# A change to a kernel

A Trainium2 kernel in raw Bass. Each change is traced through the code before it is run; then its result is given, and at the end why.

## The inputs

From the reference program:

~~~python
D_MODEL = 1024
BATCH = 1
SEQ = 512
DEPTH = 2
DEC_BATCH = 1
DEC_SEQ = 64
PAST_LEN = 256
CHUNK = 64
MLA_HEADS = 8
MLA_Q_RANK = 384
MLA_KV_RANK = 256
MLA_NOPE = 64
MLA_ROPE = 32
MLA_V = 64
MLA_SCALE = (MLA_NOPE + MLA_ROPE) ** -0.5
RET_HEADS = 4
RET_DK = 64
RET_DV = 128
BAND_HEADS = 8
BAND_HD = 64
BAND_PREV_CHUNKS = 8
BAND_WINDOW = BAND_PREV_CHUNKS * CHUNK
MAX_REL = 128
MEM_LEN = 256
MEM_HEADS = 4
MEM_HD = 128
D_FF = 4 * D_MODEL
N_BRANCH = 3
ROPE_THETA = 10000.0
EPS = 1e-6
Q_BLOCK = 128
NEG_INF = -1e30
IN_SIZES = (MLA_Q_RANK, MLA_KV_RANK, MLA_ROPE,
            RET_HEADS * RET_DK, RET_HEADS * RET_DK, RET_HEADS * RET_DV, RET_HEADS * RET_DV,
            BAND_HEADS * BAND_HD, BAND_HEADS * BAND_HD, BAND_HEADS * BAND_HD,
            N_BRANCH * D_MODEL)
IN_WIDTH = sum(IN_SIZES)
kernel_name = 'hybrid_mla_retention_band_stream_step'
~~~

The reference program's inputs, by name, type and shape:

~~~text
x_prompt: float32 [1, 512, 1024]
x_sample: float32 [1, 64, 1024]
cache_mla_ckv: float32 [2, 1, 256, 256]
cache_mla_kpe: float32 [2, 1, 256, 32]
state_ret: float32 [2, 1, 4, 64, 128]
cache_band_k: float32 [2, 1, 256, 8, 64]
cache_band_v: float32 [2, 1, 256, 8, 64]
cache_mem_k: float32 [2, 1, 256, 4, 128]
cache_mem_v: float32 [2, 1, 256, 4, 128]
mem_prompt: float32 [1, 256, 1024]
g_pre_mix: float32 [2, 1024]
w_in: float32 [2, 1024, 6816]
g_mla_q: float32 [2, 384]
w_mla_uq: float32 [2, 384, 8, 96]
g_mla_kv: float32 [2, 256]
w_mla_ukv: float32 [2, 256, 8, 128]
g_ret_gn: float32 [2, 512]
band_rel_bias: float32 [2, 8, 257]
w_br_a: float32 [2, 512, 1024]
w_br_b: float32 [2, 512, 1024]
w_br_c: float32 [2, 512, 1024]
b_gate: float32 [2, 3072]
w_out: float32 [2, 1024, 1024]
g_post_mix: float32 [2, 1024]
g_pre_mem: float32 [2, 1024]
g_mem: float32 [2, 1024]
w_mem_q: float32 [2, 1024, 4, 128]
w_mem_k: float32 [2, 1024, 4, 128]
w_mem_v: float32 [2, 1024, 4, 128]
w_mem_o: float32 [2, 4, 128, 1024]
g_post_mem: float32 [2, 1024]
g_pre_ff: float32 [2, 1024]
w_up: float32 [2, 1024, 4096]
w_down: float32 [2, 4096, 1024]
g_post_ff: float32 [2, 1024]
~~~

## The kernel

This version passes the check below. Parts that the changes do not touch are left out, as marked.

~~~python
from contextlib import ExitStack
import numpy as np
import concourse.bass as bass
from concourse import mybir
F32 = mybir.dt.float32
F32R = mybir.dt.float32r
ALU = mybir.AluOpType
ACT = mybir.ActivationFunctionType
AX_X = mybir.AxisListType.X
P = 128
DEPTH = 2
D = 1024
SEQ, DEC, PAST, MEM = 512, 64, 256, 256
NT = SEQ + DEC
HALF = NT // 2
KEYS = NT + PAST
KT = D // P
MLA_HEADS, NOPE, ROPE, MLA_V = 8, 64, 32, 64
QK = NOPE + ROPE
QR, CR = 384 // P, 256 // P
RET_HEADS, RET_DK, RET_DV = 4, 64, 128
BAND_HEADS, BAND_HD = 8, 64
MEM_HEADS, MEM_HD = 4, 128
# ... lines 24 to 50 left out
for _n, _w in (("ident", P), ("ones", P), ("rot_ret", P), ("rot_pe", P), ("first", P), ("neg", P),
# ... lines 52 to 56 left out
Q_TILES = [(i * P, P, [(0, (i + 1) * P)], [(j * P, P, j) for j in range(i + 1)]) for i in range(SEQ // P)]
Q_TILES.append((SEQ, DEC, [(NT, PAST), (SEQ, DEC)], [(0, P, 4), (P, P, 5), (2 * P, DEC, 6)]))
MEM_TILES = [(i * P, P, [(0, MEM)], [(0, P, 0), (P, P, 1)]) for i in range(SEQ // P)]
MEM_TILES.append((SEQ, DEC, [(MEM, MEM)], [(0, P, 2), (P, P, 3)]))
NQ = len(Q_TILES)
V_TOKENS = [(i * P, P, i) for i in range(SEQ // P)]
# ... lines 63 to 68 stand in the diff
GATES = 3 * KT + RET_HEADS
REQS = 25
READY = 27
STORES = 2 + 2 * 2 + 2 * (BAND_HEADS // 2) + 2 * MEM_HEADS
PHASES = 4
def build(nc, x_in, mem_in, w_in, ckv_in, kpe_in, state_in, bandk_in, bandv_in, memk_in, memv_in,
          bias_in, gain_in, const_in, rope_in, y_out, ckv_out, kpe_out, retp_out, rets_out,
          bandk_out, bandv_out, memk_out, memv_out):
    with ExitStack() as ctx:
# ... lines 78 to 83 left out
        def tiles(ap, k):
            return ap.rearrange("p (k n) -> p k n", k=k)
# ... lines 86 to 88 left out
        rstd = sb("rstd", NT)
# ... lines 90 to 94 left out
        bias_sb = sb("bias", 2 * 512)
# ... lines 96 to 98 left out
        small = sb("small", 16)
# ... lines 100 to 103 left out
        X, M = tiles(x_sb[:, :], KT), tiles(m_sb[:, :], KT)
        TMP, Q, K = tiles(tmp_sb[:, :], 2), tiles(q_sb[:, :], 2), tiles(k_sb[:, :], 2)
        V = v_sb[:, :].rearrange("p (s t n) -> p s t n", s=2, t=7)
        PROB, BIAS = tiles(prob_sb[:, :], 2), tiles(bias_sb[:, :], 2)
        COS, SIN = cs_sb[:, 0:NT], cs_sb[:, NT:2 * NT]
        SQ = Q
        vT = tmp_sb[:, 0:KEYS]
# ... lines 111 to 120 left out
        U_HL = region(U0, KT, NT), region(U0 + KT * NT, KT, NT)
        O_HL = region(O0, OT, NT), region(O0 + OT * NT, OT, NT)
        ZQ_HL = region(Z0 - 0, QR, NT), region(Z0 + QR * NT, QR, NT)
        CKV_HL = region(Z0 + 2 * QR * NT, CR, KEYS), region(Z0 + 2 * QR * NT + CR * KEYS, CR, KEYS)
        H_HL = region(O0, KT, NT), region(Z0, KT, NT)
        MEM_HL = region(Z0, KT, MEM), region(Z0 + KT * MEM, KT, MEM)
        job_ps = [bank(f"job{i}", 2) for i in range(2)]
        score_ps = [bank(f"score{i}", 1) for i in range(2)]
        turn_ps = bank("turn", 1)
        out_ps = bank("outp", 1)
        def halves(ap):
            return ap.rearrange("p (b n) -> p b n", b=2)
        def job_halves(s, p0=0, p1=P):
            return halves(job_ps[s][p0:p1, :])[:, :, 0:HALF]
        def cst(name, i=0, w=1, p0=0, p1=P):
            return const[p0:p1, CONST[name] + i:CONST[name] + i + w]
# ... lines 137 to 142 left out
        job_done, job_free, gate_done = sem("job_done"), sem("job_free"), sem("gate_done")
# ... lines 144 to 146 left out
        score_done, negmax, exp_done, probs = sem("score_done"), sem("negmax"), sem("exp_done"), sem("probs")
# ... lines 148 to 150 left out
        kv_loaded = [sem(f"kv_loaded{i}") for i in range(2)]
# ... lines 152 to 158 left out
        def _(pe):
# ... lines 160 to 163 left out
            with pe.Fori(0, DEPTH) as l:
                n = dict(job=0, unit=0, freed=0, gate=0, sq=0, squ=0, ready=0, item=0)
                at = dict(job=0, unit=0)
                owner = [("job_free", -2), ("job_free", -1)]
                def slot(freed_by="dve"):
                    s = n["job"] % 2
                    who, i = owner[s]
                    if who == "job_free":
                        pe.wait_ge(job_free, l * DVE_FREED + at["job"] + i + 3)
# ... lines 173 to 182 left out
                def evicted():
                    pe.wait_ge(job_free, l * DVE_FREED + at["job"] + n["freed"] + 2)
# ... lines 185 to 189 left out
                def unit():
                    pe.wait_ge(lo_done, l * UNITS + at["unit"] + n["unit"] + 3)
                    s = n["unit"] % RING
                    n["unit"] += 1
                    return s
                def project(s, kt, hl, at_col=0, step=P, m=P, pieces=HALVES, each_ready=False, freed_by="dve",
                            k0=0):
                    ps = slot(freed_by)
                    for k in range(kt):
                        if each_ready and k % 2 == 0:
                            wait_ready()
                        c = at_col + k * step
                        for w, x in ((WHI, hl[0]), (WHI, hl[1]), (WLO, hl[0])):
                            for po, nn, so in pieces:
                                mm = pe.matmul(ps[0:m, po:po + nn], w[:, s, c:c + m], x[:, k, so:so + nn],
                                               start=(k == 0 and w is WHI and x is hl[0]),
                                               stop=(k == kt - 1 and w is WLO))
                    mm.then_inc(job_done, 1)
                def plain(lhsT, rhs, m=P, pieces=HALVES):
                    ps = slot()
                    for po, nn, so in pieces:
                        mm = pe.matmul(ps[0:m, po:po + nn], lhsT, rhs[:, so:so + nn], start=True, stop=True)
                    mm.then_inc(job_done, 1)
# ... lines 213 to 223 left out
                def turn_values(toks):
                    evicted()
                    ps = slot()
                    for c, w, t in toks:
                        o = (t // 4) * 512 + (t % 4) * P
                        mm = pe.transpose(ps[0:w, o:o + P], vT[:, c:c + w], IDENT)
                    mm.then_inc(job_done, 1)
                def scores(i, head):
                    qs, q0, kr, mask, tile = head["q"], head["rows"][0], head["rows"], head["mask"], head["tiles"]
                    t0, nq, segs, _ = tile[i]
                    it = n["item"]
                    s = it % 2
                    pe.wait_ge(probs, l * ITEMS + it + 1)
                    if nq < P:
                        settle()
                    o = 0
                    for c, w in segs:
                        msk = mask and nq == P
                        mm = pe.matmul(score_ps[s][0:nq, o:o + w], Q[kr[0]:kr[1], qs, t0:t0 + nq],
                                       K[kr[0]:kr[1], head["k"], c:c + w], start=True, stop=not msk)
                        if msk:
                            mm = pe.matmul(score_ps[s][0:nq, w - P:w], cst("first", 0, P, 0, 1),
                                           cst("neg", 0, P, 0, 1), start=False, stop=True)
# ... lines 247 to 253 stand in the diff
                    if nq < P:
                        settle()
                    for j, (c, w, _) in enumerate(kts):
# ... lines 257 to 262 stand in the diff
                    for j, (c, w, t) in enumerate(kts):
# ... lines 264 to 283 stand in the diff
                        for e in range(2):
                            project(unit(), KT, U_HL, freed_by="act")
                        s = unit()
                        for e in range(2):
                            project(s, OT, O_HL, at_col=e * OT * P)
                stat(KT)
                for i in range(QR + CR + 1):
                    project(unit(), KT, U_HL, each_ready=(i == 0))
                stat(QR)
                stat(CR)
# ... lines 294 to 312 stand in the diff
                    project(unit(), KT, U_HL)
                    evicted()
                    plain(cst("rot_ret", 0, P), Q[:, 0])
                    plain(cst("rot_ret", 0, P), K[:, 0])
                    evicted()
                    ps = slot()
                    for c, w, t in V_TOKENS + [(SEQ, DEC, 4)]:
                        mm = pe.transpose(ps[0:w, t * P:(t + 1) * P], K[:, 0, c:c + w], IDENT)
                    mm.then_inc(job_done, 1)
                    for j in range(2):
                        r0, r1 = j * RET_DK, (j + 1) * RET_DK
                        project(unit(), KT, U_HL)
                        turn_values(V_TOKENS + [(SEQ, DEC, 4)])
# ... lines 326 to 338 left out
                        for c, w, t in V_TOKENS + [(SEQ, DEC, 4)]:
                            cross = t > 0
                            mm = pe.matmul(ps[:, t * P:t * P + w], V[:, 0, t, :], prob_sb[:, t * P:t * P + w],
# ... lines 342 to 347 left out
                        evicted()
                        plain(ONES, TMP[:, 0])
                        wait_ready()
                        plain(ONES, TMP[:, 0])
                        project(unit(), KT, U_HL)
# ... lines 353 to 387 stand in the diff
                        project(s, OT, O_HL, at_col=e * OT * P)
                stat(KT)
                stat(KT)
                for _ in range(4):
                    wait_ready()
                settle()
                with pe.Fori(0, FF_CHUNKS) as c:
                    at["job"], at["unit"] = c * (2 * KT), c * (2 * KT)
                    for e in range(KT):
                        project(unit(), KT, U_HL)
                    for e in range(KT):
                        if e == 0:
                            evicted()
# ... lines 401 to 413 left out
        def _(pool):
# ... lines 415 to 425 left out
        def _(act):
# ... lines 427 to 429 left out
            def hi(g, turn, u):
                act.wait_ge(raw_loaded[u % RAW], (turn + u // RAW + 1) * 16)
# ... lines 432 to 441 left out
            with act.Fori(0, DEPTH) as l:
                n = dict(job=0, unit=0, gate=0, squ=0, sq=0, ask=0, item=0)
                at = dict(job=0, unit=0)
                def place():
                    u = n["unit"]
                    act.wait_ge(job_done, l * JOBS + at["job"] + n["job"] + 1)
                    hi(None, l * (UNITS // RAW) + at["unit_raw"], u + 3)
                    act.wait_ge(lo_done, l * UNITS + at["unit"] + u + 2 + 1 + 2)
                    load(l * UNITS + at["unit"] + (u + 4), u + 4)
                    n["unit"] += 1
# ... lines 452 to 455 left out
                def squares(src, kt, w=NT):
                    asked()
                    for k in range(kt):
# ... lines 459 to 461 left out
                        act.activation(SQ[:, k % 2, 0:w], src(k), ACT.Square).then_inc(sq_ready, 1)
                    n["job"] += 1
                    root(rstd[:, 0:w])
                def root(ap):
                    asked()
                    act.activation(ap, ap, ACT.Sqrt).then_inc(act_done, 1)
                def exps(i, head):
                    it = n["item"]
# ... lines 470 to 489 stand in the diff
                        place()
                        n["job"] += 1
                        act.wait_ge(job_done, l * JOBS + n["job"] + 1)
                        act.activation(halves(TMP[:, e % 2]), job_halves((n["job"] - 1) % 2), ACT.Sigmoid,
                                       bias=g_col("b_gate", b * KT + e)).then_inc(gate_done, 1)
                        n["gate"] += 1
                        if e % 2:
                            place()
                            n["job"] += 2
                squares(lambda k: X[:, k], KT)
                for _ in range(U_MLA_IN):
                    place()
                    n["job"] += 1
# ... lines 503 to 515 stand in the diff
                    n["job"] += 1
                    place()
                    n["job"] += 1 + 2 + 1
                    for j in range(2):
                        place()
                        n["job"] += 5
                        n["job"] += 2
                        root(rstd[:, :])
                        place()
                        n["job"] += 1
                        act.wait_ge(job_done, l * JOBS + n["job"] + 1)
                        act.activation(halves(TMP[:, 0]), job_halves((n["job"] - 1) % 2), ACT.Sigmoid)\
# ... lines 528 to 542 stand in the diff
                    n["job"] += 1
# ... lines 544 to 560 stand in the diff
                squares(lambda k: M[:, k], KT)
                squares(lambda k: X[:, k], KT)
                with act.Fori(0, FF_CHUNKS) as c:
                    at["job"], at["unit"], at["unit_raw"] = c * (2 * KT), c * (2 * KT), c * (2 * KT // RAW)
                    for _ in range(2 * KT):
                        place()
                        n["job"] += 1
                at["job"] = at["unit"] = at["unit_raw"] = 0
                n["unit"] += (FF_CHUNKS - 1) * 2 * KT
# ... lines 570 to 572 left out
                for _ in range(SPARE):
# ... lines 574 to 578 left out
        def _(dve):
            v = nc.vector
            dve.sem_inc(job_free, 2)
# ... lines 582 to 589 left out
            with dve.Fori(0, DEPTH) as l:
                n = dict(job=0, freed=0, gate=0, ready=0, ask=0, done=0, item=0, store=0)
                at = dict(job=0)
                def job():
                    n["job"] += 1
                    dve.wait_ge(job_done, l * JOBS + at["job"] + n["job"] + 1)
                    return (n["job"] - 1) % 2
                def skip():
                    n["job"] += 1
                def free(ins):
                    n["freed"] += 1
                    ins.then_inc(job_free, 1)
# ... lines 602 to 614 left out
                def copy_job(dst, p0=0, p1=P):
                    s = job()
                    free(v.tensor_copy(halves(dst), job_halves(s, p0, p1)))
                def store(ins=None):
                    n["store"] += 1
                    dve.drain()
                    dve.sem_inc(store_asked, 1)
                def wait_stores():
                    dve.wait_ge(stored, (l * STORES + n["store"]) * 16)
                def inv_root(scale, w=NT):
                    s = job()
                    if w == NT:
                        dst, src = halves(rstd[:, :]), job_halves(s)
                    else:
                        dst, src = rstd[:, 0:w], job_ps[s][:, 0:w]
# ... lines 630 to 673 left out
                def maxima(i, head):
                    it = n["item"]
                    s = it % 2
                    t0, nq, segs, _ = head["tiles"][i]
                    w = sum(x[1] for x in segs)
                    dve.wait_ge(score_done, l * ITEMS + it + 1)
                    src = score_ps[s][0:nq, 0:w]
                    if head["bias"] is not None:
                        h = head["bias"]
                        if i == 0:
                            dve.wait_ge(b_loaded[h % 2], (l * 4 + h // 2 + 1) * 16)
                        b0 = 512 - w if nq == P else P
                        v.scalar_tensor_tensor(out=PROB[0:nq, s, 0:w], in0=src, scalar=BAND_HD ** -0.5,
# ... lines 687 to 698 stand in the diff
                    dve.wait_ge(exp_done, l * ITEMS + it + 1)
                    v.reciprocal(small[0:nq, s * 4 + 3:s * 4 + 4], small[0:nq, s * 4 + 2:s * 4 + 3])
# ... lines 701 to 706 stand in the diff
                    part = [k for k in kts if k[1] < P]
                    a = probT[:, 0:len(full) * P].rearrange("p (k n) -> p k n", n=P)[:, :, 0:nq]
                    b = turn_ps[:, 0:len(full) * P].rearrange("p (k n) -> p k n", n=P)[:, :, 0:nq]
                    ins = v.tensor_copy(a, b)
                    for k in part:
# ... lines 712 to 732 stand in the diff
                        if e % 2 == 0:
                            skip()
                            skip()
                        s = job()
                        n["gate"] += 1
                        dve.wait_ge(gate_done, l * GATES + n["gate"])
                        if first:
                            free(v.tensor_tensor(halves(M[:, e]), job_halves(s), halves(TMP[:, e % 2]), ALU.mult))
                        else:
                            v.tensor_tensor(halves(TMP[:, e % 2]), job_halves(s), halves(TMP[:, e % 2]), ALU.mult)
                            dve.drain()
                            free(v.tensor_tensor(M[:, e], M[:, e], TMP[:, e % 2], ALU.add))
# ... lines 745 to 767 left out
                z = Z0 + 2 * QR * NT
                split(m_sb[:, QR * NT:QR * NT + CR * KEYS], arena[:, z:z + CR * KEYS],
                      arena[:, z + CR * KEYS:z + 2 * CR * KEYS])
                dve.drain()
                s = job()
                free(v.tensor_tensor(halves(rstd[NOPE:QK, :]), job_halves(s, NOPE, QK), halves(SIN[NOPE:QK, :]),
                                     ALU.mult))
                v.tensor_tensor(TMP[NOPE:QK, 0], TMP[NOPE:QK, 0], COS[NOPE:QK, :], ALU.mult)
                dve.drain()
                for b in range(2):
                    ins = v.tensor_tensor(K[NOPE:QK, b, 0:NT], TMP[NOPE:QK, 0], rstd[NOPE:QK, :], ALU.add)
                is_ready(ins)
# ... lines 780 to 812 stand in the diff
                branch(True)
                dve.wait_ge(r_loaded, (l + 1) * 16 * RET_LOADS)
                v.memset(V[DEC:P, 0, 4, :], 0.0)
                v.memset(prob_sb[DEC:P, 512:512 + DEC], 0.0)
                for p in range(RET_HEADS // 2):
                    copy_job(Q[:, 0])
                    copy_job(K[:, 0, 0:NT])
                    dve.drain()
                    s = job()
                    v.tensor_tensor(halves(rstd[:, :]), job_halves(s), halves(SIN), ALU.mult)
                    v.tensor_tensor(Q[:, 0], Q[:, 0], COS, ALU.mult)
                    dve.drain()
                    free(v.tensor_tensor(Q[:, 0], Q[:, 0], rstd[:, :], ALU.add))
# ... lines 826 to 847 left out
                    for j in range(2):
# ... lines 849 to 863 left out
                        for t in range(1, 4):
                            dve.drain()
                            v.scalar_tensor_tensor(out=ST[r0:r1, t, :], in0=ST[r0:r1, t - 1, :], scalar=gp,
                                                   in1=job_ps[s][r0:r1, t * P:(t + 1) * P], op0=ALU.mult, op1=ALU.add)
                        free(v.scalar_tensor_tensor(out=ST[r0:r1, 5, :], in0=ST[r0:r1, 4, :], scalar=gs,
                                                    in1=job_ps[s][r0:r1, 512:512 + P], op0=ALU.mult, op1=ALU.add))
                        is_ready(v.tensor_copy(small[:, 12:13], small[:, 13:14]))
                        s = job()
                        v.tensor_copy(TMP[:, 0, 0:SEQ], job_ps[s][:, 0:SEQ])
                        free(v.tensor_copy(TMP[:, 0, SEQ:NT], job_ps[s][:, 512:512 + DEC]))
                        dve.drain()
                        s = job()
                        free(v.scalar_tensor_tensor(out=halves(TMP[:, 1]), in0=job_halves(s), scalar=-1.0 / RET_DV,
                                                    in1=halves(TMP[:, 0]), op0=ALU.mult, op1=ALU.add))
                        dve.drain()
                        is_ready(v.tensor_tensor(TMP[:, 0], TMP[:, 1], TMP[:, 1], ALU.mult))
# ... lines 880 to 888 stand in the diff
                        v.tensor_tensor(TMP[:, 1], TMP[:, 1], TMP[:, 0], ALU.mult)
                        dve.drain()
                        split(TMP[:, 1], O_HL[0][:, h], O_HL[1][:, h])
                        dve.drain()
                    store()
                    store()
                is_ready(v.tensor_copy(small[:, 12:13], small[:, 13:14]))
                dve.drain()
# ... lines 897 to 918 stand in the diff
                branch(False)
                dve.drain()
                for k in range(0, KT, 2):
                    is_ready(split(M[:, k:k + 2], U_HL[0][:, k:k + 2], U_HL[1][:, k:k + 2]))
                for k in range(KT):
                    copy_job(M[:, k])
# ... lines 925 to 928 left out
                dve.sem_inc(settled[1], 1)
                squares_may_start()
                inv_root(1.0 / D, MEM)
                norm_split(lambda k: M[:, k, 0:MEM], "mem", KT, MEM_HL, MEM, each=False)
# ... lines 933 to 954 stand in the diff
                post_norm("post_mem")
                squares_may_start()
                inv_root(1.0 / D)
                norm_split(lambda k: X[:, k], "pre_ff", KT, U_HL)
                v.memset(m_sb[:, :], 0.0)
                dve.drain()
                with dve.Fori(0, FF_CHUNKS) as c:
                    at["job"] = c * (2 * KT)
                    for e in range(KT):
                        s = job()
                        v.tensor_scalar(halves(TMP[:, e % 2]), job_halves(s), 0.0, None, ALU.max)
# ... lines 966 to 984 left out
        def _(sp):
# ... lines 986 to 990 left out
            with sp.Fori(0, DEPTH) as l:
                n = dict(store=0)
                def store(dst, src):
                    n["store"] += 1
                    sp.wait_ge(store_asked, l * STORES + n["store"])
                    sp.dma_start(dst, src).then_inc(stored, 16)
# ... lines 997 to 1017 left out
                def load_band(p):
                    sp.dma_start(K[:, p % 2, NT:KEYS], bandk_in[bass.ds(l, 1), p].rearrange("a p n -> p (a n)"))\
                        .then_inc(kv_loaded[p % 2], 16)
                    sp.dma_start(V[:, p % 2, 4:6, :], bandv_in[bass.ds(l, 1), p].rearrange("a p t n -> p (a t) n"))\
                        .then_inc(kv_loaded[p % 2], 16)
# ... lines 1023 to 1025 left out
                for p in range(BAND_HEADS // 2):
                    store(bandk_out[bass.ds(l, 1), p].rearrange("a p n -> p (a n)"), K[:, p % 2, 0:NT])
                    store(bandv_out[bass.ds(l, 1), p].rearrange("a p n -> p (a n)"), vT[:, 0:NT])
                    for h in (2 * p, 2 * p + 1):
                        if h + 2 < BAND_HEADS:
                            sp.wait_ge(out_free, l * ITEMS + I_BAND + (h + 1) * NQ + 1)
# ... lines 1032 to 1034 left out
                def load_mem(h):
                    sp.dma_start(K[:, h % 2, MEM:2 * MEM], memk_in[bass.ds(l, 1), h].rearrange("a p n -> p (a n)"))\
                        .then_inc(kv_loaded[h % 2], 16)
                    sp.dma_start(V[:, h % 2, 2:4, :], memv_in[bass.ds(l, 1), h].rearrange("a p t n -> p (a t) n"))\
                        .then_inc(kv_loaded[h % 2], 16)
# ... lines 1040 to 1043 left out
                sp.dma_start(M[:, :, 0:MEM], mem_in).then_inc(mem_loaded, 16)
                for h in range(MEM_HEADS):
                    store(memk_out[bass.ds(l, 1), h].rearrange("a p n -> p (a n)"), K[:, h % 2, 0:MEM])
                    store(memv_out[bass.ds(l, 1), h].rearrange("a p n -> p (a n)"), vT[:, 0:MEM])
                    if h + 2 < MEM_HEADS:
                        sp.wait_ge(out_free, l * ITEMS + I_MEM + (h + 1) * NQ + 1)
# ... lines 1050 to 1059 left out
def counted(**n):
    want = dict(job=JOBS, unit=UNITS, freed=DVE_FREED, gate=GATES, ready=READY, ask=REQS, item=ITEMS, done=ROOTS,
                store=STORES)
# ... lines 1063 to 1110 left out
def kernel(**inputs):
# ... lines 1112 to 1119 left out
    def add(*parts):
# ... lines 1121 to 1123 left out
    off = np.concatenate([[0], np.cumsum(sizes)])
# ... lines 1125 to 1165 left out
        for _ in range(SPARE):
            units.append(np.zeros((P, D), np.float32))
        assert len(units) == (l + 1) * UNITS
    for _ in range(LEAD):
# ... lines 1170 to 1177 left out
    bias = a["band_rel_bias"][:, :, np.clip(rel, -128, 128) + 128].astype(np.float32)
# ... lines 1179 to 1183 left out
    ins = dict(
# ... lines 1185 to 1191 left out
        bias=bias, gain=gains, const=consts, rope=rope)
# ... lines 1193 to 1212 left out
    cut = lambda t: (np.ascontiguousarray(t[:, None, :SEQ]), np.ascontiguousarray(t[:, None, SEQ:]))
# ... lines 1214 to 1216 left out
~~~

## The check

Each version is built for the chip and then run in the instruction-level simulator with its race detector on. The run must end, and the outputs must be finite and agree with the reference within bounds. A version can fail by a data race, a semaphore race, a deadlock, NaN or inf, wrong values, a read of memory that it has not written, or a refusal by the build. The simulator fills memory that was never written with NaN and refuses most reads of bytes that still belong to an earlier tile.

## Change 1, to the kernel above

~~~diff
--- before.py
+++ after.py
@@ -63,6 +63,16 @@
 ITEMS = (MLA_HEADS + BAND_HEADS + MEM_HEADS) * NQ
 I_BAND = MLA_HEADS * NQ
 I_MEM = I_BAND + BAND_HEADS * NQ
+def plan(groups, per_group, offsets):
+    at = {}
+    for g in range(1, groups):
+        for step, off in enumerate(offsets):
+            assert off < per_group - 2
+            at.setdefault(max(0, (g - 1) * per_group + off), []).append((g, step))
+    return at
+PLAN_MLA = plan(MLA_HEADS, NQ, (-1, 0, 1, 2))
+PLAN_BAND = plan(BAND_HEADS // 2, 2 * NQ, (1, 3, 5, 7))
+PLAN_MEM = plan(MEM_HEADS, NQ, (-1, 0, 1, 2))
 HALVES = [(0, HALF, 0), (512, HALF, HALF)]
 JOBS = 258
 DVE_FREED = JOBS - 3 * KT
@@ -247,7 +257,7 @@
                         o += w
                     mm.then_inc(score_done, 1)
                     n["item"] += 1
-                def turn_and_sum(it, i, head):
+                def turn(it, i, head):
                     t0, nq, _, kts = head["tiles"][i]
                     pe.wait_ge(probs, l * ITEMS + it + 3)
                     pe.wait_ge(turned, l * ITEMS + it + 1)
@@ -257,6 +267,8 @@
                         mm = pe.transpose(turn_ps[0:w, j * P:j * P + nq], PROB[0:nq, it % 2, c:c + w],
                                           cst("ident", 0, nq, 0, nq))
                     mm.then_inc(turn_done, 1)
+                def weigh(it, i, head):
+                    t0, nq, _, kts = head["tiles"][i]
                     pe.wait_ge(turned, l * ITEMS + it + 2)
                     pe.wait_ge(out_free, l * ITEMS + it + 1)
                     v0, v1, o0 = head["v"]
@@ -264,20 +276,28 @@
                         mm = pe.matmul(out_ps[o0:o0 + v1 - v0, 0:nq], V[0:w, head["vs"], t, v0:v1],
                                        probT[0:w, j * P:j * P + nq], start=(j == 0), stop=(j == len(kts) - 1))
                     mm.then_inc(out_done, 1)
-                def attend(heads, prep):
+                def attend(heads, steps, when):
                     flat = [(h, i) for h in heads for i in range(NQ)]
                     base = n["item"]
-                    prep(0)
+                    groups = {0: steps(0)}
+                    for step in groups[0]:
+                        step()
                     evicted()
-                    scores(0, flat[0][0])
-                    for j, (h, i) in enumerate(flat):
-                        if "prep" in h and i == 1:
-                            prep(h["prep"])
-                        if j + 1 < len(flat):
-                            if i == NQ - 1:
+                    for h, i in flat[:2]:
+                        scores(i, h)
+                    for j in range(len(flat) + 1):
+                        if j:
+                            weigh(base + j - 1, flat[j - 1][1], flat[j - 1][0])
+                        if j < len(flat):
+                            turn(base + j, flat[j][1], flat[j][0])
+                        if j + 2 < len(flat):
+                            if flat[j + 2][1] == 0:
                                 evicted()
-                            scores(flat[j + 1][1], flat[j + 1][0])
-                        turn_and_sum(base + j, i, h)
+                            scores(flat[j + 2][1], flat[j + 2][0])
+                        for g, step in when.get(j, ()):
+                            if g not in groups:
+                                groups[g] = steps(g)
+                            groups[g][step]()
                     pe.wait_ge(out_free, l * ITEMS + n["item"] + 1)
                 def branch():
                     for e2 in range(KT // 2):
@@ -294,19 +314,22 @@
                 evicted()
                 plain(cst("rot_pe", 0, QK, 0, QK), TMP[0:QK, 0], m=QK)
                 wait_ready()
-                def prep_mla(h):
-                    s = unit()
-                    project(s, QR, ZQ_HL, step=QK, m=QK)
-                    project(s, CR, CKV_HL, at_col=QR * QK)
-                    project(s, CR, CKV_HL, at_col=QR * QK, pieces=[(0, PAST, NT)])
-                    pe.wait_ge(job_free, l * DVE_FREED + at["job"] + n["freed"] + 2 - 2)
-                    plain(cst("rot_pe", 0, QK, 0, QK), Q[0:QK, h % 2], m=QK)
-                    turn_values(V_TOKENS + [(NT, P, 4), (NT + P, P, 5), (SEQ, DEC, 6)])
+                def steps_mla(h):
+                    s = []
+                    def queries():
+                        s.append(unit())
+                        project(s[0], QR, ZQ_HL, step=QK, m=QK)
+                    def keys_values():
+                        project(s[0], CR, CKV_HL, at_col=QR * QK)
+                        project(s[0], CR, CKV_HL, at_col=QR * QK, pieces=[(0, PAST, NT)])
+                    def rotate():
+                        evicted()
+                        plain(cst("rot_pe", 0, QK, 0, QK), Q[0:QK, h % 2], m=QK)
+                    return [queries, keys_values, rotate,
+                            lambda: turn_values(V_TOKENS + [(NT, P, 4), (NT + P, P, 5), (SEQ, DEC, 6)])]
                 heads = [dict(q=h % 2, k=h % 2, rows=(0, QK), mask=True, tiles=Q_TILES, vs=h % 2,
                               v=(0, MLA_V, (h % 2) * MLA_V)) for h in range(MLA_HEADS)]
-                for h in range(MLA_HEADS - 1):
-                    heads[h]["prep"] = h + 1
-                attend(heads, prep_mla)
+                attend(heads, steps_mla, PLAN_MLA)
                 branch()
                 for p in range(RET_HEADS // 2):
                     project(unit(), KT, U_HL)
@@ -353,35 +376,31 @@
                         n["gate"] += 1
                 wait_ready()
                 branch()
-                def prep_band(p):
-                    for _ in range(3):
-                        project(unit(), KT, U_HL)
-                    turn_values(V_TOKENS + [(SEQ, DEC, 6)])
-                    pe.wait_ge(kv_loaded[p % 2], (l * 4 + p // 2 + 1) * 32)
+                def steps_band(p):
+                    def values():
+                        turn_values(V_TOKENS + [(SEQ, DEC, 6)])
+                        pe.wait_ge(kv_loaded[p % 2], (l * 4 + p // 2 + 1) * 32)
+                    return [lambda: project(unit(), KT, U_HL)] * 3 + [values]
                 heads = [dict(q=h // 2 % 2, k=h // 2 % 2, rows=((h % 2) * 64, (h % 2) * 64 + 64), mask=False,
                               tiles=Q_TILES, vs=h // 2 % 2, v=((h % 2) * 64, (h % 2) * 64 + 64, (h % 2) * 64))
                          for h in range(BAND_HEADS)]
-                for p in range(BAND_HEADS // 2 - 1):
-                    heads[2 * p + 1]["prep"] = p + 1
-                attend(heads, prep_band)
+                attend(heads, steps_band, PLAN_BAND)
                 branch()
                 for e in range(KT):
                     project(unit(), KT, U_HL, each_ready=(e == 0))
                 stat(KT)
                 stat(KT, [(0, MEM, 0)])
                 stat(KT)
-                def prep_mem(h):
-                    project(unit(), KT, MEM_HL, pieces=[(0, MEM, 0)])
-                    project(unit(), KT, MEM_HL, pieces=[(0, MEM, 0)])
-                    turn_values([(0, P, 0), (P, P, 1)])
-                    project(unit(), KT, U_HL, each_ready=(h == 0))
-                    pe.wait_ge(kv_loaded[h % 2], (l * 4 + 2 + h // 2 + 1) * 32)
+                def steps_mem(h):
+                    def query():
+                        project(unit(), KT, U_HL, each_ready=(h == 0))
+                        pe.wait_ge(kv_loaded[h % 2], (l * 4 + 2 + h // 2 + 1) * 32)
+                    return [lambda: project(unit(), KT, MEM_HL, pieces=[(0, MEM, 0)])] * 2 + [
+                        lambda: turn_values([(0, P, 0), (P, P, 1)]), query]
                 heads = [dict(q=h % 2, k=h % 2, rows=(0, P), mask=False, tiles=MEM_TILES, vs=h % 2, v=(0, P, 0))
                          for h in range(MEM_HEADS)]
-                for h in range(MEM_HEADS - 1):
-                    heads[h]["prep"] = h + 1
                 wait_ready()
-                attend(heads, prep_mem)
+                attend(heads, steps_mem, PLAN_MEM)
                 for e2 in range(KT // 2):
                     s = unit()
                     for e in range(2):
@@ -470,20 +489,21 @@
                     _, nq, segs, _ = head["tiles"][i]
                     w = sum(s[1] for s in segs)
                     act.wait_ge(negmax, l * ITEMS + it + 1)
-                    src = score_ps[it % 2][0:nq, 0:w] if head["scale"] else PROB[0:nq, it % 2, 0:w]
+                    src = score_ps[it % 2][0:nq, 0:w] if not head["bias"] else PROB[0:nq, it % 2, 0:w]
                     act.activation(PROB[0:nq, it % 2, 0:w], src, ACT.Exp,
-                                   bias=small[0:nq, it % 2 * 4 + 1:it % 2 * 4 + 2], scale=head["scale"] or 1.0,
+                                   bias=small[0:nq, it % 2 * 4 + 1:it % 2 * 4 + 2],
                                    accum_out=small[0:nq, it % 2 * 4 + 2:it % 2 * 4 + 3]).then_inc(exp_done, 1)
                     n["item"] += 1
-                def attend(heads, prep):
+                def attend(heads, steps, when):
                     flat = [(h, i) for h in heads for i in range(NQ)]
-                    prep(0)
+                    for step in steps(0):
+                        step()
                     exps(0, flat[0][0])
-                    for j, (h, i) in enumerate(flat):
-                        if "prep" in h and i == 1:
-                            prep(h["prep"])
+                    for j in range(len(flat)):
                         if j + 1 < len(flat):
                             exps(flat[j + 1][1], flat[j + 1][0])
+                        for g, step in when.get(j, ()):
+                            steps(g)[step]()
                 def branch(b):
                     asked()
                     for e in range(KT):
@@ -503,13 +523,16 @@
                 squares(lambda k: ZQ[:, k], QR)
                 squares(lambda k: CKV[:, k, 0:NT], CR)
                 n["job"] += 1
-                def prep_mla(h):
-                    place()
-                    n["job"] += 5
-                heads = [dict(tiles=Q_TILES, scale=QK ** -0.5) for h in range(MLA_HEADS)]
-                for h in range(MLA_HEADS - 1):
-                    heads[h]["prep"] = h + 1
-                attend(heads, prep_mla)
+                def count(jobs, places=0):
+                    def step():
+                        for _ in range(places):
+                            place()
+                        n["job"] += jobs
+                    return step
+                def steps_mla(h):
+                    return [count(1, 1), count(2), count(1), count(1)]
+                heads = [dict(tiles=Q_TILES, bias=False) for h in range(MLA_HEADS)]
+                attend(heads, steps_mla, PLAN_MLA)
                 branch(0)
                 for p in range(RET_HEADS // 2):
                     place()
@@ -528,15 +551,10 @@
                             .then_inc(gate_done, 1)
                         n["gate"] += 1
                 branch(1)
-                def prep_band(p):
-                    for _ in range(3):
-                        place()
-                        n["job"] += 1
-                    n["job"] += 1
-                heads = [dict(tiles=Q_TILES, scale=None) for h in range(BAND_HEADS)]
-                for p in range(BAND_HEADS // 2 - 1):
-                    heads[2 * p + 1]["prep"] = p + 1
-                attend(heads, prep_band)
+                def steps_band(p):
+                    return [count(1, 1)] * 3 + [count(1)]
+                heads = [dict(tiles=Q_TILES, bias=True) for h in range(BAND_HEADS)]
+                attend(heads, steps_band, PLAN_BAND)
                 branch(2)
                 for _ in range(KT):
                     place()
@@ -544,17 +562,10 @@
                 squares(lambda k: M[:, k], KT)
                 squares(lambda k: M[:, k, 0:MEM], KT, MEM)
                 squares(lambda k: X[:, k], KT)
-                def prep_mem(h):
-                    place()
-                    n["job"] += 1
-                    place()
-                    n["job"] += 1 + 1
-                    place()
-                    n["job"] += 1
-                heads = [dict(tiles=MEM_TILES, scale=MEM_HD ** -0.5) for h in range(MEM_HEADS)]
-                for h in range(MEM_HEADS - 1):
-                    heads[h]["prep"] = h + 1
-                attend(heads, prep_mem)
+                def steps_mem(h):
+                    return [count(1, 1), count(1, 1), count(1), count(1, 1)]
+                heads = [dict(tiles=MEM_TILES, bias=False) for h in range(MEM_HEADS)]
+                attend(heads, steps_mem, PLAN_MEM)
                 for _ in range(KT // 2):
                     place()
                     n["job"] += 2
@@ -687,12 +698,10 @@
                                                in1=BIAS[0:nq, h % 2, b0:b0 + w], op0=ALU.mult, op1=ALU.add)
                         dve.drain()
                         src = PROB[0:nq, s, 0:w]
-                    v.reduce_max(small[0:nq, s * 4:s * 4 + 1], src, AX_X)
-                    dve.drain()
-                    v.tensor_scalar(small[0:nq, s * 4 + 1:s * 4 + 2], small[0:nq, s * 4:s * 4 + 1],
-                                    -(head["scale"] or 1.0), None, ALU.mult).then_inc(negmax, 1)
+                    v.tensor_reduce(small[0:nq, s * 4 + 1:s * 4 + 2], src, AX_X, ALU.max, negate=True)\
+                        .then_inc(negmax, 1)
                     n["item"] += 1
-                def finish(it, i, head):
+                def normalise(it, i, head):
                     s = it % 2
                     t0, nq, segs, kts = head["tiles"][i]
                     w = sum(x[1] for x in segs)
@@ -701,6 +710,8 @@
                     dve.drain()
                     v.tensor_scalar(PROB[0:nq, s, 0:w], PROB[0:nq, s, 0:w], small[0:nq, s * 4 + 3:s * 4 + 4], None,
                                     ALU.mult).then_inc(probs, 1)
+                def copy_turned(it, i, head):
+                    t0, nq, segs, kts = head["tiles"][i]
                     dve.wait_ge(turn_done, l * ITEMS + it + 1)
                     dve.wait_ge(out_done, l * ITEMS + it + 1)
                     full = [k for k in kts if k[1] == P]
@@ -712,21 +723,29 @@
                         j = len(full)
                         ins = v.tensor_copy(probT[0:k[1], j * P:j * P + nq], turn_ps[0:k[1], j * P:j * P + nq])
                     ins.then_inc(turned, 1)
+                def split_output(it, i, head):
+                    t0, nq, _, _ = head["tiles"][i]
                     dve.wait_ge(out_done, l * ITEMS + it + 2)
                     ot, o0, o1 = head["o"]
                     split(out_ps[o0:o1, 0:nq], O_HL[0][o0:o1, ot, t0:t0 + nq], O_HL[1][o0:o1, ot, t0:t0 + nq])\
                         .then_inc(out_free, 1)
-                def attend(heads, prep):
+                def attend(heads, steps, when):
                     flat = [(h, i) for h in heads for i in range(NQ)]
                     base = n["item"]
-                    prep(0)
+                    for step in steps(0):
+                        step()
                     maxima(0, flat[0][0])
-                    for j, (h, i) in enumerate(flat):
-                        if "prep" in h and i == 1:
-                            prep(h["prep"])
+                    for j in range(len(flat) + 1):
+                        if j < len(flat):
+                            normalise(base + j, flat[j][1], flat[j][0])
                         if j + 1 < len(flat):
                             maxima(flat[j + 1][1], flat[j + 1][0])
-                        finish(base + j, i, h)
+                        if j:
+                            split_output(base + j - 1, flat[j - 1][1], flat[j - 1][0])
+                            for g, step in when.get(j - 1, ()):
+                                steps(g)[step]()
+                        if j < len(flat):
+                            copy_turned(base + j, flat[j][1], flat[j][0])
                 def branch(first):
                     squares_may_start()
                     for e in range(KT):
@@ -780,33 +799,34 @@
                 store()
                 store()
                 dve.drain()
-                def prep_mla(h):
+                def steps_mla(h):
                     b = h % 2
-                    copy_job(Q[0:QK, b], 0, QK)
-                    s = job()
-                    v.tensor_copy(halves(K[0:NOPE, b, 0:NT]), job_halves(s, 0, NOPE))
-                    free(v.tensor_copy(halves(vT[:, 0:NT]), job_halves(s)))
-                    s = job()
-                    v.tensor_copy(K[0:NOPE, b, NT:KEYS], job_ps[s][0:NOPE, 0:PAST])
-                    free(v.tensor_copy(vT[:, NT:KEYS], job_ps[s][:, 0:PAST]))
-                    dve.drain()
-                    rope_q(b)
-                    s = job()
-                    v.tensor_copy(V[:, b, 0:4, 0:MLA_V], tiles(job_ps[s][:, 0:512], 4)[:, :, NOPE:P])
-                    v.tensor_copy(V[:, b, 4:6, 0:MLA_V], tiles(job_ps[s][:, 512:768], 2)[:, :, NOPE:P])
-                    free(v.tensor_copy(V[0:DEC, b, 6, 0:MLA_V], job_ps[s][0:DEC, 768 + NOPE:768 + P]))
-                def rope_q(b):
-                    s = job()
-                    v.tensor_tensor(halves(rstd[NOPE:QK, :]), job_halves(s, NOPE, QK), halves(SIN[NOPE:QK, :]),
-                                    ALU.mult)
-                    v.tensor_tensor(Q[NOPE:QK, b], Q[NOPE:QK, b], COS[NOPE:QK, :], ALU.mult)
-                    dve.drain()
-                    free(v.tensor_tensor(Q[NOPE:QK, b], Q[NOPE:QK, b], rstd[NOPE:QK, :], ALU.add))
-                heads = [dict(tiles=Q_TILES, scale=QK ** -0.5, bias=None,
+                    def queries():
+                        s = job()
+                        free(v.tensor_scalar(halves(Q[0:QK, b]), job_halves(s, 0, QK), QK ** -0.5, None, ALU.mult))
+                    def keys_values():
+                        s = job()
+                        v.tensor_copy(halves(K[0:NOPE, b, 0:NT]), job_halves(s, 0, NOPE))
+                        free(v.tensor_copy(halves(vT[:, 0:NT]), job_halves(s)))
+                        s = job()
+                        v.tensor_copy(K[0:NOPE, b, NT:KEYS], job_ps[s][0:NOPE, 0:PAST])
+                        free(v.tensor_copy(vT[:, NT:KEYS], job_ps[s][:, 0:PAST]))
+                    def rotate():
+                        s = job()
+                        v.tensor_tensor(halves(rstd[NOPE:QK, :]), job_halves(s, NOPE, QK), halves(SIN[NOPE:QK, :]),
+                                        ALU.mult)
+                        v.tensor_tensor(Q[NOPE:QK, b], Q[NOPE:QK, b], COS[NOPE:QK, :], ALU.mult)
+                        dve.drain()
+                        free(v.tensor_tensor(Q[NOPE:QK, b], Q[NOPE:QK, b], rstd[NOPE:QK, :], ALU.add))
+                    def values():
+                        s = job()
+                        v.tensor_copy(V[:, b, 0:4, 0:MLA_V], tiles(job_ps[s][:, 0:512], 4)[:, :, NOPE:P])
+                        v.tensor_copy(V[:, b, 4:6, 0:MLA_V], tiles(job_ps[s][:, 512:768], 2)[:, :, NOPE:P])
+                        free(v.tensor_copy(V[0:DEC, b, 6, 0:MLA_V], job_ps[s][0:DEC, 768 + NOPE:768 + P]))
+                    return [queries, keys_values, rotate, values]
+                heads = [dict(tiles=Q_TILES, bias=None,
                               o=(h // 2, h % 2 * 64, h % 2 * 64 + 64)) for h in range(MLA_HEADS)]
-                for h in range(MLA_HEADS - 1):
-                    heads[h]["prep"] = h + 1
-                attend(heads, prep_mla)
+                attend(heads, steps_mla, PLAN_MLA)
                 dve.drain()
                 wait_stores()
                 dve.sem_inc(phase_done, 1)
@@ -880,9 +900,9 @@
                         inv_root(1.0 / RET_DV)
                         v.scalar_tensor_tensor(out=TMP[:, 1], in0=TMP[:, 1], scalar=g_col("ret_gn", h),
                                                in1=rstd[:, :], op0=ALU.mult, op1=ALU.mult)
+                        dve.drain()
                         s = job()
                         n["gate"] += 1
-                        dve.drain()
                         dve.wait_ge(gate_done, l * GATES + n["gate"])
                         free(v.tensor_tensor(halves(TMP[:, 0]), job_halves(s), halves(TMP[:, 0]), ALU.mult))
                         dve.drain()
@@ -897,22 +917,21 @@
                 wait_stores()
                 dve.sem_inc(phase_done, 1)
                 branch(False)
-                def prep_band(p):
+                def steps_band(p):
                     b = p % 2
-                    copy_job(Q[:, b])
-                    wait_stores()
-                    copy_job(K[:, b, 0:NT])
-                    copy_job(vT[:, 0:NT])
-                    s = job()
-                    v.tensor_copy(V[:, b, 0:4, :], tiles(job_ps[s][:, 0:512], 4))
-                    free(v.tensor_copy(V[0:DEC, b, 6, :], job_ps[s][0:DEC, 1024 - 256:1024 - 128]))
-                    store()
-                    store()
-                heads = [dict(tiles=Q_TILES, scale=None, bias=h, o=(h // 2, h % 2 * 64, h % 2 * 64 + 64))
+                    def keys():
+                        wait_stores()
+                        copy_job(K[:, b, 0:NT])
+                    def values():
+                        s = job()
+                        v.tensor_copy(V[:, b, 0:4, :], tiles(job_ps[s][:, 0:512], 4))
+                        free(v.tensor_copy(V[0:DEC, b, 6, :], job_ps[s][0:DEC, 768:768 + P]))
+                        store()
+                        store()
+                    return [lambda: copy_job(Q[:, b]), keys, lambda: copy_job(vT[:, 0:NT]), values]
+                heads = [dict(tiles=Q_TILES, bias=h, o=(h // 2, h % 2 * 64, h % 2 * 64 + 64))
                          for h in range(BAND_HEADS)]
-                for p in range(BAND_HEADS // 2 - 1):
-                    heads[2 * p + 1]["prep"] = p + 1
-                attend(heads, prep_band)
+                attend(heads, steps_band, PLAN_BAND)
                 dve.drain()
                 wait_stores()
                 dve.sem_inc(phase_done, 1)
@@ -933,22 +952,26 @@
                 squares_may_start()
                 inv_root(1.0 / D)
                 norm_split(lambda k: X[:, k], "pre_mem", KT, U_HL)
-                def prep_mem(h):
+                def steps_mem(h):
                     b = h % 2
-                    wait_stores()
-                    s = job()
-                    free(v.tensor_copy(K[:, b, 0:MEM], job_ps[s][:, 0:MEM]))
-                    s = job()
-                    free(v.tensor_copy(vT[:, 0:MEM], job_ps[s][:, 0:MEM]))
-                    s = job()
-                    free(v.tensor_copy(V[:, b, 0:2, :], tiles(job_ps[s][:, 0:256], 2)))
-                    store()
-                    store()
-                    copy_job(Q[:, b])
-                heads = [dict(tiles=MEM_TILES, scale=MEM_HD ** -0.5, bias=None, o=(h, 0, P)) for h in range(MEM_HEADS)]
-                for h in range(MEM_HEADS - 1):
-                    heads[h]["prep"] = h + 1
-                attend(heads, prep_mem)
+                    def keys():
+                        wait_stores()
+                        s = job()
+                        free(v.tensor_copy(K[:, b, 0:MEM], job_ps[s][:, 0:MEM]))
+                    def values_t():
+                        s = job()
+                        free(v.tensor_copy(vT[:, 0:MEM], job_ps[s][:, 0:MEM]))
+                    def values():
+                        s = job()
+                        free(v.tensor_copy(V[:, b, 0:2, :], tiles(job_ps[s][:, 0:256], 2)))
+                        store()
+                        store()
+                    def queries():
+                        s = job()
+                        free(v.tensor_scalar(halves(Q[:, b]), job_halves(s), MEM_HD ** -0.5, None, ALU.mult))
+                    return [keys, values_t, values, queries]
+                heads = [dict(tiles=MEM_TILES, bias=None, o=(h, 0, P)) for h in range(MEM_HEADS)]
+                attend(heads, steps_mem, PLAN_MEM)
                 wait_stores()
                 for k in range(KT):
                     copy_job(M[:, k])
~~~

### Trace

1. The hunks, in order.
- Constants: `plan` builds PLAN_MLA, PLAN_BAND and PLAN_MEM, which map an item index to (group, step) pairs.
- PE: `turn_and_sum` splits into `turn` (turn_ps) and `weigh` (probT, V, out_ps). `attend` runs scores two items ahead, delays `weigh` by one item, and spreads preparation by plan.
- PE: `prep_*` becomes `steps_*`; these touch job_ps, job_free, job_done, Q and vT.
- ACT: `exps` drops its scale; `attend` follows the plan; `count` adjusts job counters.
- DVE: `maxima` uses one negated `tensor_reduce` into small; `finish` becomes `normalise`, `copy_turned` and `split_output`; `attend` is reordered; a drain moves above `job()` in retention.
- DVE: `steps_*` replace preps, with the score scale folded into Q for MLA and memory.

2. Plan by hand. `NQ` is 4 + 1 = 5. PLAN_MLA is `plan(8, 5, (-1, 0, 1, 2))`, and the assertion `off < per_group - 2` holds as 2 < 3. For g=1 the keys are max(0, -1) = 0, 0, 1, 2, so at[0] = [(1,0), (1,1)], at[1] = [(1,2)] and at[2] = [(1,3)]. For g=2 they are 4, 5, 6, 7; for g=7 they are 29, 30, 31, 32. Only g=1 puts two steps under one key. PLAN_BAND (offsets 1, 3, 5, 7 of 10) never collides. PLAN_MEM again gives two steps at key 0.

3. Score banks and PROB. `scores(j+2)` waits `probs >= it + 1`. With `turn` waiting `it + 3` for its own `normalise`, the seed is 2, so the wait means `normalise(j)` is done. That follows exp(j) and the maxima of j, so score_ps[j%2] is free. For the band bias, `maxima(j+1)` overwrites PROB slot (j-1)%2. DVE ran `copy_turned(j-1)` earlier, and that waits `turn_done >= it + 1`, so the transposes of j-1 have read it. ACT's exp(j+1) is behind `negmax` of j+1. Closed.

4. turn_ps, probT and out_ps. `turn(j)` waits `turned >= it + 1`, the copy of j-1, so turn_ps is free. `weigh(j-1)` waits `turned` at the copy of j-1 and `out_free` at the split of j-2. `copy_turned(j)` waits `out_done >= it + 1`, which is `weigh(j-1)` with the seed of 1. That seed's line is left out, but 0 would block the first copy of the passing code, whose own `weigh` waits for that copy, and 2 would let the first split run before its matmul. All three buffers close.

5. Does the item pipeline by itself progress? DVE at j=1 does `normalise(1)`, `maxima(2)`, `split_output(0)`. PE issues scores(2) at j=0 before its steps, so `maxima(2)` is fed. `split_output(0)` waits `out_done >= it + 2`, hence `weigh(0)`. PE reaches `weigh(0)` only at j=1, after every step in `when.get(0)`. So the question is whether a step at PE j=0 needs anything DVE does after `split_output(0)`.

6. The MLA steps at key 0. PE runs `queries`, one `project`, and then `keys_values`, two `project` calls: three jobs, called a, b, c. There are two slots: `s = n["job"] % 2` over `job_ps` of two banks-pairs. Before the loop, `evicted()` follows the group 0 steps, so both slots are empty. Job a takes one slot and b the other, neither blocked. Job c takes the slot of a. All three have `freed_by="dve"`, so `slot` goes through `if who == "job_free"` to `pe.wait_ge(job_free, ... + i + 3)`, where i is the index of a. With `dve.sem_inc(job_free, 2)` as the seed, that value needs a's own free. The bookkeeping lines of `slot` that update the owner are left out; the initial entries -2 and -1 and the seed 2 show the numbering. Reusing the slot without that free would overwrite a before it is copied.

7. Who frees a? DVE's `queries` does, with `free(v.tensor_scalar(halves(Q[0:QK, b]), ...))`. Its call is `for g, step in when.get(j - 1, ())` inside `if j:`, so key 0 is served at DVE j=1, directly after `split_output(base + 0, ...)`. DVE j=0 runs only `normalise(0)`, `maxima(1)` and `copy_turned(0)`; it frees no job.

8. The cycle with l=0 and base=0:
- PE, j=0: turn(0), scores(2), project a, project b, then project c waits for the free of a.
- DVE, j=1: normalise(1) and maxima(2) go through, then `split_output(0)` waits `out_done >= 2`.
- out_done reaches 2 only by `weigh(0)`, which is in PE's program after c.
- The free of a is in DVE's program after that wait.

ACT cannot help. Its key 0 steps only call `place()` and count jobs, and it increments neither `out_done` nor `job_free`. The sequence does not depend on timing, so the suspicion ends in a hang in the first MLA attend.

9. The old form avoided this. DVE ran `prep` before `finish(base + j)`, so all five jobs were drained without waiting on a matmul that PE had queued behind them. Middle trips of the new form also escape: at key 4 PE issues one job, and at key 5 two jobs b, c. There c needs a of key 4, which DVE serves at j=5 after `split_output(4)`; that needs `weigh(4)`, which PE runs at j=5 before its key 5 steps. `rotate` at key 6 starts with `evicted()`, served the same way. Only the clamp to 0 merges three jobs.

10. Memory at key 0: `keys` and `values_t` are one job each, two slots, both empty after the initial `evicted()`. No third job, so no block. `values` at key 1 has its `evicted()` covered by DVE j=1, since PE did `weigh(0)` before. Closed.

11. Values. Scaling Q by `QK ** -0.5` before the rotation is linear, since both the rot_pe product and the COS product take the scaled Q. The MLA mask adds its large negative number unscaled, which still drives exp to zero. `negate=True` gives the bias that the removed multiply gave, now with no scale. Memory Q is scaled likewise, and the band keeps `BAND_HD ** -0.5` in its bias instruction. V's last slice `768:768 + P` equals the old `1024 - 256:1024 - 128`. The Trainium skill says that a same-engine read after write on Vector needs a separation; the drain removed from `maxima` had stood between two instructions that are now one, and ACT reads behind `negmax`.

12. Weighing. No earlier fault appears: steps 3 and 4 close score_ps, PROB, turn_ps, probT and out_ps. The hang is certain on every schedule and comes at the first group change of MLA in the first layer. The forecast is that PE stalls at job c on `job_free`, DVE stalls on `out_done`, and the run never ends.

Verdict before the run: it deadlocks (chance of passing: 3 in 100).

### Result

The version deadlocked.

~~~text
DeadlockException: Deadlock detected!
simulate(): machine quiescent with 21 timeline(s) still parked — deadlock:
  core 0 I-11116: parked on SemWait { wait: SyncWait { sync_type: semaphore, id: 118, ant_name: Some("out_done"), wait_mode: sem_ge_reg, wait_value: None, wait_reg: Some("DVE_tmp_11100") }, receive_overhead_ns: 7 }
  core 0 I-14194: parked on SemWait { wait: SyncWait { sync_type: semaphore, id: 131, ant_name: Some("phase_done"), wait_mode: sem_ge_reg, wait_value: None, wait_reg: Some("SP_tmp_14191") }, receive_overhead_ns: 0 }
  core 0 I-616: parked on SemWait { wait: SyncWait { sync_type: semaphore, id: 105, ant_name: Some("job_free"), wait_mode: sem_ge_reg, wait_value: None, wait_reg: Some("PE_tmp_613") }, receive_overhead_ns: 29 }
  core 0 I-8363: parked on SemWait { wait: SyncWait { sync_type: semaphore, id: 102, ant_name: Some("hi_done"), wait_mode: sem_ge_reg, wait_value: None, wait_reg: Some("Pool_tmp_8360") }, receive_overhead_ns: 35 }
[cut]
~~~

## Trying a fix

Step 8 found it: DVE `I-11116` on `out_done` is `split_output(0)`, and PE `I-616` on `job_free` is the third job of key 0. The clamp in `plan` must yield a separate key -1. The `phase_done` and `hi_done` waits printed are likely downstream; the message is cut.

~~~diff
--- before.py
+++ after.py
@@ -69,5 +69,5 @@
         for step, off in enumerate(offsets):
             assert off < per_group - 2
-            at.setdefault(max(0, (g - 1) * per_group + off), []).append((g, step))
+            at.setdefault((g - 1) * per_group + off, []).append((g, step))
     return at
 PLAN_MLA = plan(MLA_HEADS, NQ, (-1, 0, 1, 2))
@@ -284,10 +284,9 @@
                         step()
                     evicted()
-                    for h, i in flat[:2]:
-                        scores(i, h)
-                    for j in range(len(flat) + 1):
-                        if j:
+                    scores(0, flat[0][0])
+                    for j in range(-1, len(flat) + 1):
+                        if j > 0:
                             weigh(base + j - 1, flat[j - 1][1], flat[j - 1][0])
-                        if j < len(flat):
+                        if 0 <= j < len(flat):
                             turn(base + j, flat[j][1], flat[j][0])
                         if j + 2 < len(flat):
@@ -499,6 +498,5 @@
                     for step in steps(0):
                         step()
-                    exps(0, flat[0][0])
-                    for j in range(len(flat)):
+                    for j in range(-1, len(flat)):
                         if j + 1 < len(flat):
                             exps(flat[j + 1][1], flat[j + 1][0])
@@ -743,6 +741,6 @@
                         if j:
                             split_output(base + j - 1, flat[j - 1][1], flat[j - 1][0])
-                            for g, step in when.get(j - 1, ()):
-                                steps(g)[step]()
+                        for g, step in when.get(j - 1, ()):
+                            steps(g)[step]()
                         if j < len(flat):
                             copy_turned(base + j, flat[j][1], flat[j][0])
~~~

PE issues job a after `scores(1)` and before `turn(0)`; DVE frees it at j=0, before any `split_output`. Job c then finds its slot free, and `rotate` waits for frees that follow `weigh(0)`. All three engines keep one job order and unchanged totals. Memory's `keys` also moves to key -1, where its `wait_stores` needs only group 0's stores. The left-out `settle` and later phases, hidden by the stall, remain the risk. Chance of passing: 83 in 100.

The patched version passed the check.

The run confirms that a separate key -1 removes the stall and that the job counts still agree; the patched version was not run on a chip. It cures the fault and keeps the spread steps. It changes the order a little: PE now issues group 1's first step before `turn` of item 0, in memory attention too, where step 10 had found no stall and which the first run never reached. "Job c then finds its slot free" says too much: PE may still have to wait there for the free of a, but that free no longer stands behind a wait for `weigh(0)`. "must yield a separate key -1" is too strong, since other splits of the three jobs could do. The `settle` risk was a guess at left-out lines.

## Why change 1 failed

The rule comes from the code: no wait may need an increment that is queued behind it in a cycle of waits. With two slots, a third job needs the first one's free, so that free has to stand on DVE ahead of any wait for PE's later work. Before the change, DVE ran the whole `prep` ahead of `finish`. The cycle follows from the program order of PE and DVE alone, so a chip should hang too (not run); the Trainium skill's page on debugging hangs names unsatisfiable semaphore waits as a usual cause of a hang.

The trace in hindsight. The forecast before the first run was right, and steps 6 to 8 decided it. Step 12 places the hang "at the first group change", which is not exact: by step 8 it comes at item 0 of group 0, while group 1 is being prepared. The pass of the patched version supports the clamp as the cause. Step 4's seed of 1 for `out_done` rested on a left-out line and was inferred from the waits; step 6 inferred the owner updates in `slot`; step 11 took the mask constant, also left out, as large. The patched version settles that the reordered scores, PROB and output and the folded scale pass in the simulator; it settles nothing about the chip.

To carry over. When preparation is spread over a software pipeline by a table, count the jobs that land on each key, clamped first entries included, against the free slots. Where a job has to wait for a slot, check that the other engine's free of that slot does not stand behind a wait for work that the producer has queued after that job.
